# Two-layer modulated hybrid of attention and state-space mixers with squared-ReLU MLP

A Trainium2 kernel in Tile, and a series of changes to it. Each change is traced through the code, then its result is given.

The kernel runs two layers (`DEPTH = 2`) over 512 sequence and 256 context tokens, held as eight feature blocks of 128 partitions. Each layer normalises and modulates the blocks, projects them, runs the mixers `mla`, `swa`, `na` and `ssd`, projects out and applies a squared-ReLU MLP; a final norm writes `out`. The dense products split each operand into a float32r high part and a low remainder and accumulate three matmuls per block in PSUM. PSUM is divided into `ps_s`, two slots of two banks, and `ps_t`, four slots of one bank, which the vector and scalar engines evacuate. Generators interleave the phases in the code, and tracked tile dependencies together with the slot count of each tag order the engines.

## The inputs

The reference program's inputs, by name, type and shape:

~~~text
x: float32 [1, 512, 1024]
c: float32 [1, 1024]
ctx: float32 [1, 256, 1024]
c_ctx: float32 [1024]
w_mod: float32 [2, 1024, 6144]
b_mod: float32 [2, 6144]
g_norm1: float32 [2, 1024]
w_in: float32 [2, 1024, 2728]
na_rpb: float32 [2, 4, 15, 31]
swa_sink: float32 [2, 4]
mla_g_q: float32 [2, 256]
mla_g_kv: float32 [2, 128]
mla_w_uq: float32 [2, 256, 384]
mla_w_ukv: float32 [2, 128, 512]
ssd_conv_w: float32 [2, 5, 768]
ssd_conv_b: float32 [2, 768]
ssd_dt_bias: float32 [2, 2, 4]
ssd_a_log: float32 [2, 2, 4]
ssd_d: float32 [2, 4]
ssd_g_norm: float32 [2, 256]
w_out: float32 [2, 1024, 1024]
g_norm2: float32 [2, 1024]
w_mlp1: float32 [2, 1024, 4096]
w_mlp2: float32 [2, 4096, 1024]
g_final: float32 [1024]
~~~

## The kernel

This version passes the check below. Parts that the changes do not touch are left out, as marked.

~~~python
from contextlib import ExitStack
import concourse.bass as bass
import concourse.tile as tile
from concourse import mybir
from concourse._compat import with_exitstack
F32 = mybir.dt.float32
F32R = mybir.dt.float32r
I32 = mybir.dt.int32
AF = mybir.ActivationFunctionType
ALU = mybir.AluOpType
AX = mybir.AxisListType
P = 128
KD = 8
SEQ = 512
CTX = 256
T = SEQ + CTX
DEPTH = 2
EPS = 1e-6
BIG = 1e30
GW = 64
GH = 8
IN_BLOCKS = (
# ... lines 23 to 31 left out
BLK = {(g, i): n for n, (g, i, _) in enumerate(IN_BLOCKS)}
NB = 424
VEC = {}
_at = 0
for _n, _w in (("b_mod", 48), ("g1", 8), ("g2", 8), ("gf", 8), ("g_q", 2), ("g_kv", 1), ("conv_b", 6),
               ("conv_w", 30), ("ssd_g", 2), ("d_skip", 2), ("sink", 4), ("a_log", 8), ("dt_bias", 8)):
    VEC[_n] = (_at, _at + _w)
    _at += _w
NVEC = _at
NU = 39
OS, OM, ON, OD = 0, 2, 4, 6
REUSE = 3
NAHEAD = (2, 4)
PACE = (6, 4, 4)
CON = {}
_at = 0
for _n, _w in (("ident", 128), ("up", 128), ("lo", 128), ("perm_s", 128), ("perm_m", 128), ("band", 384),
               ("krc", 128), ("krs", 128), ("sel", 2)):
    CON[_n] = (_at, _at + _w)
    _at += _w
NCON = _at
@with_exitstack
def kernel_body(ctx: ExitStack, tc: tile.TileContext, D: dict, out: bass.AP, dbg=None):
    nc = tc.nc
    V = nc.vector
    A = nc.scalar
    G = nc.gpsimd
    PE = nc.tensor
    counter = [0]
    def nm(s):
        counter[0] += 1
        return f"{s}_{counter[0]}"
    cp = ctx.enter_context(tc.tile_pool(name="cp", bufs=1))
    wp = ctx.enter_context(tc.tile_pool(name="wp", bufs=3))
    up = ctx.enter_context(tc.tile_pool(name="up", bufs=NU))
    kp = ctx.enter_context(tc.tile_pool(name="kp", bufs=1))
    sp = ctx.enter_context(tc.tile_pool(name="sp", bufs=2))
    ps_s = ctx.enter_context(tc.tile_pool(name="ps_s", bufs=2, space=bass.MemoryType.PSUM))
    ps_t = ctx.enter_context(tc.tile_pool(name="ps_t", bufs=4, space=bass.MemoryType.PSUM))
    def unit(tag, name, dtype=F32):
        if tag == "u":
            return up.tile([P, T], dtype, tag="u", name=name)
        return kp.tile([P, 776], dtype, tag=tag, name=name, bufs={"pr": 4, "pT": 3, "q": 3}[tag])
    def pss():
        return ps_s.tile([P, 1024], F32, tag="s", name=nm("pS"))
    def pst():
        return ps_t.tile([P, 512], F32, tag="t", name=nm("pt"))
    con = cp.tile([P, NCON], F32, tag="con", name="con")
    G.dma_start(con, D["con"])
    cv = {k: con[:, a:b] for k, (a, b) in CON.items()}
    ident = cv["ident"]
    ones = cp.tile([P, P], F32, tag="ones", name="ones")
    V.memset(ones, 1.0)
    zeros = cp.tile([P, 256], F32, tag="zeros", name="zeros")
    V.memset(zeros, 0.0)
    vecs = []
    for l in range(DEPTH):
        t = cp.tile([P, NVEC], F32, tag=f"vec{l}", name=f"vec{l}")
        G.dma_start(t, D["vec"][l])
        vecs.append({k: t[:, a:b] for k, (a, b) in VEC.items()})
        vecs[l]["conv"] = t[:, VEC["conv_b"][0]:VEC["conv_w"][1]]
    craw = cp.tile([P, KD, 2], F32, tag="craw", name="craw")
    nc.sync.dma_start(craw, D["cT"])
    cact = cp.tile([P, KD, 32], F32, tag="cact", name="cact")
    V.memset(cact, 0.0)
    cth = cp.tile([P, KD, 2], F32, tag="cth", name="cth")
# ... lines 98 to 100 left out
    mods = [cp.tile([P, 48, 2], F32, tag=f"mod{l}", name=f"mod{l}") for l in range(DEPTH)]
    gsc = [cp.tile([P, 2, KD, 2], F32, tag=f"gsc{l}", name=f"gsc{l}") for l in range(DEPTH)]
    def mod_steps(l):
        steps = []
        for grp in range(1 if l == 0 else 0, 3):
            box = {}
            for k in range(KD):
                def step(grp=grp, k=k, box=box):
                    if k == 0:
                        box["ps"] = pst()
                    ws = []
                    for hf in range(2):
                        w = wp.tile([P, 1024], F32, tag="wr", name=nm("wm"))
                        c0 = grp * 2048 + hf * 1024
                        nc.sync.dma_start(w, D["w_mod"][l, k * P:(k + 1) * P, c0:c0 + 1024])
                        ws.append(w)
                    for g in range(4):
                        PE.matmul(box["ps"][32 * g:32 * g + 32, :], cact[:, k, :],
                                  ws[g // 2][:, (g % 2) * 512:(g % 2) * 512 + 512],
                                  start=k == 0, stop=k == KD - 1)
                    if k == KD - 1:
                        m = unit("q", nm("msb"))
                        A.copy(m[:, 0:512], box["ps"])
                        pt = pst()
                        for t in range(4):
                            PE.transpose(pt[:, t * P:(t + 1) * P], m[:, t * P:(t + 1) * P], ident)
                        dst = mods[l][:, grp * 16:(grp + 1) * 16, :].rearrange("p (g t) r -> p t g r", t=4)
                        src = pt.rearrange("p (t g c) -> p t g c", t=4, c=32)[:, :, :, 0:2]
                        V.tensor_copy(dst, src)
                        mv = mods[l][:, grp * 16:(grp + 1) * 16, :]
                        b = vecs[l]["b_mod"][:, grp * 16:(grp + 1) * 16]
                        V.tensor_tensor(mv, mv, b[:, :, None].to_broadcast([P, 16, 2]), ALU.add)
                        if grp == 0:
                            V.tensor_scalar(gsc[l][:, 0], mods[l][:, 8:16, :], 1.0, None, ALU.add)
                            V.tensor_tensor(gsc[l][:, 0], gsc[l][:, 0],
                                            vecs[l]["g1"][:, :, None].to_broadcast([P, KD, 2]), ALU.mult)
                        if grp == 2:
                            V.tensor_scalar(gsc[l][:, 1], mods[l][:, 32:40, :], 1.0, None, ALU.add)
                            V.tensor_tensor(gsc[l][:, 1], gsc[l][:, 1],
                                            vecs[l]["g2"][:, :, None].to_broadcast([P, KD, 2]), ALU.mult)
                steps.append(step)
        return steps
    def split_w(raw, shape, pool, th, tl, bufs=None):
        kw = {"bufs": bufs} if bufs else {}
        wh = pool.tile(shape, F32R, tag=th, name=nm(th), **kw)
        wl = pool.tile(shape, F32R, tag=tl, name=nm(tl), **kw)
        A.copy(wh, raw)
        V.tensor_tensor(wl, raw, wh.bitcast(F32), ALU.subtract)
        return wh, wl
    def load_w(src, nk):
        raw = wp.tile([P, nk, P], F32, tag="wr", name=nm("wr"))
        nc.sync.dma_start(raw, src)
        return split_w(raw, [P, nk, P], wp, "wh", "wl")
    def segs_of(full):
        return [(0, 0, SEQ), (1, SEQ, CTX)] if full else [(0, 0, SEQ)]
    def dense(src, acts, segs, evac, ks=range(KD), w=None):
        k0, nk = min(ks), max(ks) - min(ks) + 1
        wh, wl = w or load_w(src[:, k0:k0 + nk, :], nk)
        for s, c0, n in segs:
            ps = pst()
            mm = [(wh, 0, k) for k in ks] + [(wl, 0, k) for k in ks] + [(wh, 1, k) for k in ks]
            for i, (w, a, k) in enumerate(mm):
                PE.matmul(ps[:, :n], w[:, k - k0, :], acts[k][a][:, c0:c0 + n],
                          start=i == 0, stop=i == len(mm) - 1)
            evac(s, c0, n, ps[:, :n])
        return wh, wl
    def merge(*gens):
        gens = [[g, 0, n] for g, n in gens]
        while gens:
            g = min(gens, key=lambda x: (x[1] + 0.5) / x[2])
            try:
                next(g[0])
                g[1] += 1
            except StopIteration:
                gens.remove(g)
    def rsqrt_small(y, ss, n, tag):
        u = sp.tile([P, n], F32, tag=tag + "u", name=nm("rsu"))
        V.tensor_scalar(y.bitcast(I32), ss.bitcast(I32), -0.5, 1597463007.0, ALU.mult, ALU.add)
        for _ in range(3):
            V.tensor_tensor(u, y, y, ALU.mult)
            V.scalar_tensor_tensor(u, u, -0.5, ss, ALU.mult, ALU.mult)
            V.scalar_tensor_tensor(y, u, 1.5, y, ALU.add, ALU.mult)
    def rstd_col(sq, width, n_feat):
        nt = width // P
        pst_ = pst()
        for t in range(nt):
            PE.matmul(pst_[:, t:t + 1], sq[:, t * P:(t + 1) * P], ones[:, 0:1], start=True, stop=True)
        ss = sp.tile([P, nt], F32, tag=f"ss{nt}", name=nm("ss"))
        V.tensor_scalar(ss, pst_[:, :nt], 1.0 / n_feat, EPS, ALU.mult, ALU.add)
        rs = sp.tile([P, nt], F32, tag=f"rs{nt}", name=nm("rs"))
        rsqrt_small(rs, ss, nt, f"r{nt}")
        return rs
    def bcast(rs, width):
        nt = width // P
        pb = pss() if width > 512 else pst()
        for t in range(nt):
            PE.matmul(pb[:, t * P:(t + 1) * P], rs[:, t:t + 1].to_broadcast([P, P]), ident, start=True, stop=True)
        return pb
    def rstd_bcast(sq, width, n_feat):
        return bcast(rstd_col(sq, width, n_feat), width)
    def norm_seg(h, c0, n, order, acts, gs=None, shift=None, r=0, final=None):
        cs = slice(c0, c0 + n)
        acc = None
        for d in order:
            q = unit("q", nm("sq"))
            A.activation(q[:, :n], h[d][:, cs], AF.Square)
            if acc is None:
                acc = q
            else:
                G.tensor_tensor(acc[:, :n], acc[:, :n], q[:, :n], ALU.add)
            yield
        rs = rstd_col(acc, n, 1024)
        yield
        pb = bcast(rs, n)
        yield
        if final is not None:
            for d in order:
                final(d, cs, pb[:, :n])
                yield
            return
        if not acts:
            acts.extend((unit("u", nm("ah"), F32R), unit("u", nm("al"), F32R)) for _ in range(KD))
        for d in range(KD):
            t = unit("pr", nm("xn"))
            V.scalar_tensor_tensor(t[:, :n], h[d][:, cs], gs[:, d, r:r + 1], pb[:, :n], ALU.mult, ALU.mult)
            A.activation(acts[d][0][:, cs], t[:, :n], AF.Identity, bias=shift[:, d, r:r + 1])
            V.scalar_tensor_tensor(acts[d][1][:, cs], t[:, :n], shift[:, d, r:r + 1],
                                   acts[d][0][:, cs].bitcast(F32), ALU.add, ALU.subtract)
            yield
    def split_o(o, W):
        ah = unit("u", nm("oh"), F32R)
        al = unit("u", nm("ol"), F32R)
        A.copy(ah[:, :W], o[:, :W])
        V.tensor_tensor(al[:, :W], o[:, :W], ah[:, :W].bitcast(F32), ALU.subtract)
        return ah, al
    def dump(name, a):
        if dbg is not None and name in dbg:
            nc.sync.dma_start(dbg[name], a)
    turn = [0.0, 0.7]
    def evac(dst, src):
        turn[0] += turn[1]
        if turn[0] >= 1.0:
            turn[0] -= 1.0
            A.copy(dst, src)
        else:
            V.tensor_copy(dst, src)
    anchors = []
    LAG = 3
    def behind(fn, lag=LAG):
        if len(anchors) >= lag:
            with tc.issue_after(anchors[-lag]):
                fn()
        else:
            fn()
    def attend(q, k, parts, sinks, vt, put, sgn=-1.0):
        tabs = any(t is not None for _, _, t in parts)
        nkt = sum(n for _, n, _ in parts) // P
        probs = []
        m2 = sp.tile([P, 2], F32, tag="m2", name=nm("m2"), bufs=4)
        s2 = sp.tile([P, 2], F32, tag="s2", name=nm("s2"), bufs=4)
        for a in range(2):
            ps = pss()
            pr = unit("pr", nm("pr"))
            at, off = [], 0
            for k0, n, tab in parts:
                base = 0 if off == 0 else 512
                for c in range(0, n, 512):
                    w = min(512, n - c)
                    PE.matmul(ps[:, base + c:base + c + w], q[a], k[a][:, k0 + c:k0 + c + w], start=True, stop=True)
                at.append((base, off, n, tab))
                off += n
            mcol = m2[:, a:a + 1]
            if tabs:
                first = BIG if sinks is None else sinks[a]
                for i, (base, o0, n, tab) in enumerate(reversed(at)):
                    V.tensor_tensor_reduce(pr[:, o0:o0 + n], ps[:, base:base + n],
                                           zeros[:, :n] if tab is None else tab[a], -sgn,
                                           first if i == 0 else m2x, ALU.add, ALU.min,
                                           mcol if i == len(at) - 1 else (m2x := sp.tile([P, 1], F32, tag="m2x", name=nm("mx"), bufs=4)))
                src = pr[:, :off]
            else:
                if sgn < 0:
                    V.tensor_reduce(mcol, ps[:, :off], AX.X, ALU.min)
                else:
                    V.tensor_reduce(mcol, ps[:, :off], AX.X, ALU.max, negate=True)
                if sinks is not None:
                    V.tensor_tensor(mcol, mcol, sinks[a], ALU.min)
                src = ps[:, :off]
            A.activation(pr[:, :off], src, AF.Exp, scale=-1.0 if tabs else sgn, bias=mcol, accum_out=s2[:, a:a + 1])
            if sinks is not None:
                e1 = sp.tile([P, 1], F32, tag="e1", name=nm("e1"), bufs=4)
                A.activation(e1, sinks[a], AF.Exp, scale=-1.0, bias=mcol)
                V.tensor_tensor(s2[:, a:a + 1], s2[:, a:a + 1], e1, ALU.add)
            V.reciprocal(s2[:, a:a + 1], s2[:, a:a + 1])
            A.activation(pr[:, :off], pr[:, :off], AF.Copy, scale=s2[:, a:a + 1])
            probs.append(pr)
        pts = []
        for a in range(2):
            pT = unit("pT", nm("pT"))
            for g0 in range(0, nkt, 4):
                n = min(4, nkt - g0)
                pt = pst()
                for i in range(n):
                    PE.transpose(pt[:, i * P:(i + 1) * P], probs[a][:, (g0 + i) * P:(g0 + i + 1) * P], ident)
                evac(pT[:, g0 * P:(g0 + n) * P], pt[:, :n * P])
            pts.append(pT)
        pv = pst()
        for t in range(nkt):
            for a in range(2):
                last_mm = PE.matmul(pv[64 * a:64 * a + 64, :P], vt(a, t), pts[a][:, t * P:(t + 1) * P],
                                    start=t == 0, stop=t == nkt - 1)
        anchors.append(last_mm.ins)
        put(pv[:, :P])
    dp = ctx.enter_context(tc.tile_pool(name="dp", bufs=1, space=bass.MemoryType.DRAM))
    h = []
    for d in range(KD):
        t = unit("u", nm("h"))
        nc.scalar.dma_start(t, D["hT"][d * P:(d + 1) * P, :])
        h.append(t)
    todo = mod_steps(0)
    def more(n=1):
        for _ in range(n):
            if todo:
                todo.pop(0)()
    hold_src = [D["hT"][d * P:(d + 1) * P, :] for d in range(KD)]
    acts = []
    def first_mod(d):
        ps = pst()
        for k in range(KD):
            if k % 3 == 0:
                w = unit("u", nm("wm"))
                nk = min(3, KD - k)
                nc.sync.dma_start(w[:, :nk * 256], D["w_mod0"][d, :, k:k + nk, :].rearrange("p k c -> p (k c)"))
            g = k % 4
            PE.matmul(ps[32 * g:32 * g + 32, 0:256], cact[:, k, :], w[:, (k % 3) * 256:(k % 3) * 256 + 256],
                      start=k < 4, stop=k >= 4)
        m = sp.tile([P, 256], F32, tag="msb", name=nm("msb"), bufs=1)
        A.copy(m, ps[:, 0:256])
        pt = pst()
        for i in range(2):
            PE.matmul(pt[:, 2 * i:2 * i + 2], m[:, i * P:(i + 1) * P], cv["sel"], start=True, stop=True)
        mv = mods[0][:, 0:16, :].rearrange("p (i d) r -> p i d r", i=2)[:, :, d, :]
        b = vecs[0]["b_mod"][:, 0:16].rearrange("p (i d) -> p i d", i=2)[:, :, d]
        V.tensor_tensor(mv, pt[:, 0:4].rearrange("p (i r) -> p i r", i=2), b[:, :, None].to_broadcast([P, 2, 2]),
                        ALU.add)
        V.tensor_scalar(gsc[0][:, 0, d, :], mods[0][:, 8 + d, :], 1.0, vecs[0]["g1"][:, d:d + 1], ALU.add, ALU.mult)
    def first_norm():
        first_mod(0)
        first_mod(1)
        pbs = unit("u", nm("pbs"))
        acc = None
        for d in range(KD):
            q = unit("q", nm("sq"))
            A.activation(q[:, :T], h[d], AF.Square)
            if acc is None:
                acc = q
            else:
                V.tensor_tensor(acc[:, :T], acc[:, :T], q[:, :T], ALU.add)
        rs = rstd_col(acc, T, 1024)
        first_mod(2)
        pb = bcast(rs, T)
        first_mod(3)
        A.copy(pbs[:, 0:SEQ], pb[:, 0:SEQ])
        V.tensor_copy(pbs[:, SEQ:T], pb[:, SEQ:T])
        acts.extend((unit("u", nm("ah"), F32R), unit("u", nm("al"), F32R)) for _ in range(KD))
        yield
        gs, shift = gsc[0][:, 0], mods[0][:, 0:8, :]
        for d in range(KD):
            if d + 4 < KD:
                first_mod(d + 4)
            for s, c0, n in segs_of(True):
                cs = slice(c0, c0 + n)
                t = unit("pr", nm("xn"))
                V.scalar_tensor_tensor(t[:, :n], h[d][:, cs], gs[:, d, s:s + 1], pbs[:, cs], ALU.mult, ALU.mult)
                A.activation(acts[d][0][:, cs], t[:, :n], AF.Identity, bias=shift[:, d, s:s + 1])
                V.scalar_tensor_tensor(acts[d][1][:, cs], t[:, :n], shift[:, d, s:s + 1],
                                       acts[d][0][:, cs].bitcast(F32), ALU.add, ALU.subtract)
            yield
    rest = first_norm()
    order = ExitStack()
    order.enter_context(tc.manual_schedule(engines={nc.sync.engine}))
    next(rest)
    def transition(block, norm, parts):
        w, before = {}, iter(())
        for pi, part in enumerate(parts):
            order = range(KD) if pi % 2 == 0 else range(KD - 1, -1, -1)
            now = norm(*part, order)
            for i, d in enumerate(order):
                w[d] = block(d, part, w[d] if pi and i < REUSE else None)
                for _ in range((0, 1, 0, 1, 1, 1, 2, 2)[i]):
                    next(before, None)
                if i:
                    next(now)
            for _ in before:
                pass
            next(now)
            before = now
        return before
    for l in range(DEPTH):
        last = l == DEPTH - 1
        vec = vecs[l]
        full = segs_of(True)
        segs = segs_of(not last)
        parts = [(0, 0, 256), (0, 256, 256)] if last else full
        fine = parts if last else [(0, 0, 256), (0, 256, 256), (1, SEQ, CTX)]
        WS = sum(n for _, _, n in segs)
        mod = mods[l]
        oacts = {}
        blocks = {}
        vs = []
        dk = kp.tile([P, 6, 40], F32, tag="dk", name=nm("dk"), bufs=1)
        def vtok(t, c0, n):
            return vs[t // 2][:, (t % 2) * 384 + c0:(t % 2) * 384 + c0 + n]
        two = [pss(), pss()]
        acc = [two[i // 2][:, (i % 2) * 512:(i % 2) * 512 + NB] for i in range(4)]
        slabs = []
        def slab(pc, tiles):
            for kk in range(2):
                k = 2 * pc + kk
                for t in tiles:
                    for x, (a, w) in enumerate(((0, 0), (0, 1), (1, 0))):
                        PE.matmul(acc[t], acts[k][a][:, t * P:(t + 1) * P], slabs[pc][w][:, kk, :],
                                  start=k == 0 and x == 0, stop=k == KD - 1 and x == 2)
        late = 2 if l else 0
        for pc in range(4):
            raw = wp.tile([P, 2, NB], F32, tag="wr", name=nm("br"))
            nc.sync.dma_start(raw, D["w_b"][l, pc])
            slabs.append(split_w(raw, [P, 2, NB], wp, "wh", "wl"))
            for _ in range(PACE[2] if l else 2):
                next(rest, None)
            slab(pc, range(4))
            if pc == late:
                for _ in rest if l else ():
                    pass
                acc.extend(pst()[:, :NB] for _ in range(2))
            if pc >= late:
                slab(pc - late, (4, 5))
        for pc in range(4 - late, 4):
            slab(pc, (4, 5))
        order.close()
        vs.extend(unit("u", nm("vs")) for _ in range(3))
        for t in range(6):
            evac(vtok(t, 0, 384), acc[t][:, 0:384])
            evac(dk[:, t, :], acc[t][:, 384:424])
        vscr = dp.tile([SEQ, 256], F32, tag=f"vscr{l}", name=nm("vscr"))
        for t in range(4):
            G.dma_start(vscr[t * P:(t + 1) * P, :], vtok(t, 0, 256))
        def in_proj(g, i, sg, fn):
            dense(D["w_a"][l, BLK[g, i]], acts, sg, fn)
            more()
        def copy_to(tile_, scale=None, permute=False):
            def fn(s, c0, n, ps):
                dst = tile_[:, c0:c0 + n]
                src = ps
                if permute and s == 0:
                    dst = tile_[:, 0:SEQ].rearrange("p (c r) -> p r c", r=GH)
                    src = ps.rearrange("p (r c) -> p r c", c=GW)
                if scale is None:
                    evac(dst, src)
                else:
                    A.activation(dst, src, AF.Copy, scale=scale)
            return fn
        def proj(g, i):
            blocks[g, i] = unit("u", nm(g))
            in_proj(g, i, segs if g in ("cq", "sq", "nq") else full,
                    copy_to(blocks[g, i], scale={"sq": -0.125, "nq": 0.125}.get(g), permute=g in ("nq", "nk")))
        def small(name):
            return kp.tile([P, 6, 8], F32, tag=name, name=nm(name))
# ... lines 469 to 471 left out
        def time_steps():
# ... lines 473 to 486 left out
            ea = sp.tile([P, 8], F32, tag="ea", name=nm("ea"))
# ... lines 488 to 501 left out
        hconv = sp.tile([P, 36], F32, tag="hconv", name=nm("hconv"))
        V.tensor_scalar(hconv, vec["conv"], 0.5, None, ALU.mult)
        def conv(i):
            sg = full if i < 4 else segs
            W = sum(n for _, _, n in sg)
# ... lines 507 to 509 left out
            def put(s, c0, n, ps):
                evac(raw[:, 2 + 4 * s + c0:2 + 4 * s + c0 + n], ps)
# ... lines 512 to 526 left out
        def gate_z(i):
            z = unit("u", nm("z"))
            th = unit("q", nm("zt"))
            def put(s, c0, n, ps):
                A.activation(th[:, c0:c0 + n], ps, AF.Tanh, scale=0.5)
                A.activation(z[:, c0:c0 + n], ps, AF.Copy, scale=0.5)
            in_proj("z", i, segs, put)
            V.scalar_tensor_tensor(z[:, :WS], th[:, :WS], 1.0, z[:, :WS], ALU.add, ALU.mult)
            zs[i] = z
        def ssd():
# ... lines 537 to 540 left out
            def piece():
                if not box:
                    su = unit("u", nm("st"))
                    box.extend(su[:, 256 * i:256 * i + 256] for i in range(3))
                return box.pop(0)
            def st(t, g, di, e):
                return S[t, g][:, (2 * di + e) * 64:(2 * di + e) * 64 + 64]
            for t in order_f:
# ... lines 549 to 553 left out
                bk = kp.tile([P, 256], F32, tag="btok", name=nm("btok"), bufs=2)
                A.copy(xk, pt[:, 0:256])
                V.tensor_copy(bk, pt[:, 256:512])
                xw = kp.tile([P, 2, 2, 2, 64], F32, tag="xw", name=nm("xw"))
# ... lines 558 to 580 left out
            for t in range(WS // P):
                cs = slice(t * P, (t + 1) * P)
                for g in range(2):
                    pc = pss()
                    BT, CT = xbcT[2 + g], xbcT[4 + g]
# ... lines 586 to 602 left out
                    cb = kp.tile([P, 2, P], F32, tag="cb", name=nm("cb"), bufs=2)
                    V.tensor_tensor(cb, con[:, CON["up"][0]:CON["lo"][1]].rearrange("p (d i) -> p d i", d=2),
                                    pc[:, None, 512:640].to_broadcast([P, 2, P]), ALU.mult)
                    wt = kp.tile([P, 2, P], F32, tag="wt", name=nm("wt"), bufs=2)
# ... lines 607 to 640 left out
        def mla():
# ... lines 642 to 669 left out
            krr = kp.tile([P, 6, 32], F32, tag="krr", name=nm("krr"))
            tk = kp.tile([P, 4, 32], F32, tag="tk", name=nm("tk"))
# ... lines 672 to 729 left out
                    def vt(a, t, b=b, j=j):
                        t, hd = t if j < 4 else 4 + t, 2 * b + a
                        return vm[t // 3][:, (t % 3) * 256 + hd * 64:(t % 3) * 256 + hd * 64 + 64]
# ... lines 733 to 750 left out
        def swa():
            nsink = sp.tile([P, 4], F32, tag="nsink", name=nm("nsink"))
            V.tensor_scalar(nsink, vec["sink"], -1.0, None, ALU.mult)
            for b in range(2):
# ... lines 755 to 766 left out
                    def vt(a, t, tiles=tiles):
                        return vtok(tiles[t], 256 + 64 * a, 64)
# ... lines 769 to 773 left out
                dump(f"ob{l}{b}", os_[:, :WS])
                oacts[OS + b] = split_o(os_, WS)
        vnu = []
        def vnap(j, c0, n):
            if not vnu:
                vnu.extend(unit("u", nm("vnap")) for _ in range(2))
                for i in range(4):
                    G.dma_start(vnap(i, 0, 256), vscr.rearrange("(r j c) f -> j c r f", r=8, j=4)[i])
            return vnu[j // 2][:, (j % 2) * 256 + c0:(j % 2) * 256 + c0 + n]
        tabs = {}
        def na_tables(b):
            for i, (c0, n) in enumerate(((0, 768), (768, 512), (1280, 512))):
                tt = unit("u", nm("tab"))
                nc.sync.dma_start(tt[:, :n], D["na_tab"][l, b, :, c0:c0 + n])
                tabs[b, i] = tt[:, :n].rearrange("p (a k) -> p a k", a=2)
                yield
        def na():
            for b in range(2):
                on = unit("u", nm("on"))
                for j in range(WS // P):
                    cs = slice(j * P, (j + 1) * P)
                    lo_, hi_ = max(j - 1, 0), min(j + 1, 3)
                    nb = (hi_ - lo_ + 1) * P
                    if j < 4:
                        tt = tabs[b, (1, 0, 0, 2)[j]]
                        part = [(lo_ * P, nb, [tt[:, a] for a in range(2)]), (SEQ, CTX, None)]
                        tiles = list(range(lo_, hi_ + 1)) + [4, 5]
                    else:
                        part, tiles = [(SEQ, CTX, None)], [4, 5]
                    def vt(a, t, b=b, tiles=tiles):
                        c0 = (2 * b + a) * 64
                        return vnap(tiles[t], c0, 64) if tiles[t] < 4 else vtok(tiles[t], c0, 64)
                    def put(ps, on=on, j=j, cs=cs):
                        if j < 4:
                            dst = on[:, 0:SEQ].rearrange("p (r c) -> p c r", c=GW)[:, 16 * j:16 * j + 16, :]
                            evac(dst, ps.rearrange("p (c r) -> p c r", r=GH))
                        else:
                            evac(on[:, cs], ps)
                    attend([blocks["nq", b][64 * a:64 * a + 64, cs] for a in range(2)],
                           [blocks["nk", b][64 * a:64 * a + 64] for a in range(2)], part, None, vt, put, sgn=1.0)
                    yield
                dump(f"oa{l}{b}", on[:, :WS])
                oacts[ON + b] = split_o(on, WS)
        def calls(*fns):
            for f in fns:
                behind(f)
                yield
        KA, KB = (0, 1, 2, 3), (4, 5, 6, 7)
        h = [None] * KD
        hold = hold_src
        def out_block(d, part, s, c0, n, ks, w=None):
            if h[d] is None:
                h[d] = unit("u", nm("h"))
            src = h[d][:, c0:c0 + n]
            if part == 0:
                old = unit("pT", nm("old"))
                nc.sync.dma_start(old[:, :n], hold[d][:, c0:c0 + n])
                src = old[:, :n]
            def add(s, c0, n, ps):
                V.scalar_tensor_tensor(h[d][:, c0:c0 + n], ps, mod[:, 16 + d, s:s + 1], src, ALU.mult, ALU.add)
            return dense(D["w_out"][l, d], oacts, [(s, c0, n)], add, ks, w)
        def pj(*keys):
            return [lambda k=k: proj(*k) for k in keys]
        na_ = 2 * WS // P
        latent = mla()
        proj("ckv", 0)
        proj("cq", 0)
        next(latent)
        proj("cq", 1)
        next(latent)
        next(latent)
        time_steps()
        proj("sq", 0)
        next(latent)
        rope = [lambda: next(roped) for _ in range(3)]
        roped = swa_rope()
        merge((latent, 4 + na_),
              (calls(*pj(("sq", 1), ("sk", 0)), *rope, *pj(("nq", 0), ("nk", 0), ("nq", 1), ("nk", 1))), 9))
        merge((swa(), na_),
              (calls(*[lambda i=i: conv(i) for i in range(6)], lambda: gate_z(0), lambda: gate_z(1)), 8))
        if l == 0:
            more(len(todo))
        for b in range(2):
            for _ in na_tables(b):
                pass
        vnap(0, 0, 64)
        outa = [lambda d=d, p=p: out_block(d, 0, *p, KA) for p in parts for d in range(KD)]
        merge((ssd(), 10 + na_), (na(), na_), (calls(*outa), 18))
        nacts = []
        def norm2(s, c0, n, order):
            return norm_seg(h, c0, n, order, nacts, gsc[l][:, 1], mod[:, 24:32, :], s)
        rest = transition(lambda d, p, w: out_block(d, 1, *p, KB, w), norm2, fine)
        if not last:
            todo = mod_steps(l + 1)
            hscr = dp.tile([KD * P, SEQ], F32, tag="hscr", name=nm("hscr"))
            hold_src = [hscr[d * P:(d + 1) * P, :] for d in range(KD)]
        def up_block(qd, f, sg, out=None, w=None):
            hh, hl = out or (unit("u", nm("hh"), F32R), unit("pT" if f == KD - 1 else "u", nm("hl"), F32R))
            def act(s, c0, n, ps):
                r, r2 = unit("q", nm("r")), unit("pr", nm("r2"))
                A.activation(r[:, :n], ps, AF.Relu)
                A.activation(hh[:, c0:c0 + n], r[:, :n], AF.Square)
                V.tensor_tensor(r2[:, :n], r[:, :n], r[:, :n], ALU.mult)
                V.tensor_tensor(hl[:, c0:c0 + n], r2[:, :n], hh[:, c0:c0 + n].bitcast(F32), ALU.subtract)
            w = dense(D["w_mlp1"][l, qd * KD + f], nacts, sg, act, w=w)
            return (hh, hl), w
        def down_block(qd, d, hid, sg, w=None):
            def add(s, c0, n, ps):
                V.scalar_tensor_tensor(h[d][:, c0:c0 + n], ps, mod[:, 40 + d, s:s + 1], h[d][:, c0:c0 + n],
                                       ALU.mult, ALU.add)
            w = dense(D["w_mlp2"][l, qd, d], hid, sg, add, w=w)
            if qd == 3 and not last and sg[0][0] == 0:
                cs = slice(sg[0][1], sg[0][1] + sg[0][2])
                nc.scalar.dma_start(hold_src[d][:, cs], h[d][:, cs])
            return w
        for qd in range(4):
            hid = []
            if qd == 0:
                ahead = []
                for f in range(NAHEAD[l]):
                    ahead.append(up_block(qd, f, parts[:1]))
                    for _ in range(PACE[l]):
                        next(rest, None)
                for _ in rest:
                    pass
                for f, (o, w) in enumerate(ahead):
                    hid.append(up_block(qd, f, parts[1:], o, w if len(ahead) < 3 else None)[0])
            while len(hid) < KD:
                hid.append(up_block(qd, len(hid), segs)[0])
                more()
            if qd < 3:
                for d in range(KD):
                    down_block(qd, d, hid, segs)
        more(len(todo))
        acts = []
        if last:
            def final(d, cs, pb):
                o = unit("q", nm("fin"))
                n = cs.stop - cs.start
                V.scalar_tensor_tensor(o[:, :n], h[d][:, cs], vec["gf"][:, d:d + 1], pb, ALU.mult, ALU.mult)
                nc.sync.dma_start(out[d * P:(d + 1) * P, cs], o[:, :n])
            def norm1(s, c0, n, order):
                return norm_seg(h, c0, n, order, None, final=final)
        else:
            def norm1(s, c0, n, order):
                return norm_seg(h, c0, n, order, acts, gsc[l + 1][:, 0], mods[l + 1][:, 0:8, :], s)
        rest = transition(lambda d, p, w: down_block(3, d, hid, [p], w), norm1, fine)
    for _ in rest:
        pass
def _layout(inp):
    import numpy as np
    f = np.float32
    c_ = np.ascontiguousarray
    g = {k: np.asarray(v) for k, v in inp.items()}
    D = {}
    D["hT"] = c_(np.concatenate([g["x"][0].T, g["ctx"][0].T], axis=1))
    cc = np.stack([g["c"][0], g["c_ctx"]], axis=1)
    D["cT"] = c_(cc.reshape(KD, P, 2).transpose(1, 0, 2))
# ... lines 932 to 937 left out
    for n, i, c0 in IN_BLOCKS:
        cols.append(sq[128 * i:128 * i + 128] if n == "sq" else np.arange(c0, c0 + 128))
    wa = w_in[:, :, np.concatenate(cols)].reshape(DEPTH, KD, P, len(IN_BLOCKS), P)
    D["w_a"] = c_(wa.transpose(0, 3, 2, 1, 4))
    bc = np.concatenate([np.arange(512, 768), np.arange(1152, 1280), np.arange(2720, 2728), np.arange(1664, 1696)])
    wb = w_in[:, :, bc].reshape(DEPTH, 4, 2, P, NB)
    D["w_b"] = c_(wb.transpose(0, 1, 3, 2, 4))
    uq = np.concatenate([np.arange(96 * h, 96 * h + 64) for h in range(4)] +
# ... lines 946 to 950 left out
    rows = np.concatenate([np.arange(256 + 64 * h, 256 + 64 * h + 64) for h in (0, 2, 1, 3)] +
                          [np.arange(512, 768), np.arange(0, 256), np.arange(768, 1024)])
    wo = g["w_out"][:, rows, :].reshape(DEPTH, KD, P, KD, P)
    D["w_out"] = c_(wo.transpose(0, 3, 2, 1, 4))
    D["w_mlp1"] = c_(g["w_mlp1"].reshape(DEPTH, KD, P, 32, P).transpose(0, 3, 2, 1, 4))
    D["w_mlp2"] = c_(g["w_mlp2"].reshape(DEPTH, 4, KD, P, KD, P).transpose(0, 1, 4, 3, 2, 5))
    vec = np.zeros((DEPTH, P, NVEC), f)
    def put(l, name, a):
        lo, hi = VEC[name]
        vec[l, :, lo:hi] = a
# ... lines 961 to 976 left out
    def cput(name, a):
        lo, hi = CON[name]
        con[:, lo:hi] = a
# ... lines 980 to 990 left out
    def rope(dim):
        nf = dim // 4
        inv = (1.0 / (f(10000.0) ** (np.arange(nf, dtype=f) / f(nf)))).astype(f)
        tok = np.arange(SEQ)
        pos = np.stack([(tok // GW).astype(f), (tok % GW).astype(f)])
        d = np.arange(dim)
        half, w = d // (dim // 2), d % (dim // 2)
        ang = pos[half].astype(f) * inv[w % nf][:, None]
        return np.cos(ang).astype(f), (np.sin(ang) * np.where(w < nf, -1, 1)[:, None]).astype(f)
    c, s = rope(64)
    D["rope_s"] = c_(np.stack([np.tile(c, (2, 1)), np.tile(s, (2, 1))], axis=1))
    c, s = rope(32)
    D["rope_m"] = c_(np.stack([np.tile(c, (4, 1)), np.tile(s, (4, 1))], axis=1))
# ... lines 1004 to 1018 left out
def kernel(**inputs):
# ... lines 1020 to 1025 left out
    D = {k: nc.dram_tensor(f"in_{k}_dram", a.shape, F32, kind="ExternalInput").ap() for k, a in arrays.items()}
    out = nc.dram_tensor("out_0_dram", (1024, SEQ), F32, kind="ExternalOutput").ap()
# ... lines 1028 to 1032 left out
~~~

## The check

Each version is built for the chip and then run in the instruction-level simulator with its race detector on. The run must end, and the outputs must be finite and agree with the reference within bounds. A version can fail by a data race (a PSUM bank conflict among them), a semaphore race, a deadlock, NaN or inf, wrong values, a read of memory that it has not written, or a refusal by the build. The simulator fills memory that was never written with NaN and refuses most reads of bytes that still belong to an earlier tile. Tile gives a tile its slot at its first write; tiles of one tag take their slots in the order in which the code first writes them, while other ready work may be reordered; a deadlock over slots is found when the kernel is built.

## Change 1, to the kernel above

~~~diff
--- before.py
+++ after.py
@@ -41,6 +41,9 @@
 NU = 39
 OS, OM, ON, OD = 0, 2, 4, 6
 REUSE = 3
+WARM = (0,)
+FM = 4
+FB = 1
 NAHEAD = (2, 4)
 PACE = (6, 4, 4)
 CON = {}
@@ -258,17 +261,18 @@
         probs = []
         m2 = sp.tile([P, 2], F32, tag="m2", name=nm("m2"), bufs=4)
         s2 = sp.tile([P, 2], F32, tag="s2", name=nm("s2"), bufs=4)
+        at, off = [], 0
+        for k0, n, tab in parts:
+            at.append((0 if off == 0 else 512, off, n, tab))
+            off += n
+        pss2 = [pss(), pss()]
+        mms = [(base + c, k0 + c, min(512, n - c)) for (base, _, n, _), (k0, _, _) in zip(at, parts)
+               for c in range(0, n, 512)]
+        for to, k0, w in mms:
+            for a in range(2):
+                PE.matmul(pss2[a][:, to:to + w], q[a], k[a][:, k0:k0 + w], start=True, stop=True)
         for a in range(2):
-            ps = pss()
-            pr = unit("pr", nm("pr"))
-            at, off = [], 0
-            for k0, n, tab in parts:
-                base = 0 if off == 0 else 512
-                for c in range(0, n, 512):
-                    w = min(512, n - c)
-                    PE.matmul(ps[:, base + c:base + c + w], q[a], k[a][:, k0 + c:k0 + c + w], start=True, stop=True)
-                at.append((base, off, n, tab))
-                off += n
+            ps, pr = pss2[a], unit("pr", nm("pr"))
             mcol = m2[:, a:a + 1]
             if tabs:
                 first = BIG if sinks is None else sinks[a]
@@ -313,9 +317,10 @@
         put(pv[:, :P])
     dp = ctx.enter_context(tc.tile_pool(name="dp", bufs=1, space=bass.MemoryType.DRAM))
     h = []
+    HQ = (nc.sync, nc.scalar)
     for d in range(KD):
         t = unit("u", nm("h"))
-        nc.scalar.dma_start(t, D["hT"][d * P:(d + 1) * P, :])
+        HQ[d % len(HQ)].dma_start(t, D["hT"][d * P:(d + 1) * P, :])
         h.append(t)
     todo = mod_steps(0)
     def more(n=1):
@@ -324,6 +329,10 @@
                 todo.pop(0)()
     hold_src = [D["hT"][d * P:(d + 1) * P, :] for d in range(KD)]
     acts = []
+    def warm(n):
+        ps = pst()
+        for _ in range(n):
+            PE.matmul(ps[:, 0:256], ones, zeros, start=True, stop=True)
     def first_mod(d):
         ps = pst()
         for k in range(KD):
@@ -345,10 +354,9 @@
                         ALU.add)
         V.tensor_scalar(gsc[0][:, 0, d, :], mods[0][:, 8 + d, :], 1.0, vecs[0]["g1"][:, d:d + 1], ALU.add, ALU.mult)
     def first_norm():
-        first_mod(0)
-        first_mod(1)
         pbs = unit("u", nm("pbs"))
         acc = None
+        warm(WARM[0])
         for d in range(KD):
             q = unit("q", nm("sq"))
             A.activation(q[:, :T], h[d], AF.Square)
@@ -357,17 +365,18 @@
             else:
                 V.tensor_tensor(acc[:, :T], acc[:, :T], q[:, :T], ALU.add)
         rs = rstd_col(acc, T, 1024)
-        first_mod(2)
+        first_mod(0)
         pb = bcast(rs, T)
-        first_mod(3)
+        for d in range(1, FM):
+            first_mod(d)
         A.copy(pbs[:, 0:SEQ], pb[:, 0:SEQ])
         V.tensor_copy(pbs[:, SEQ:T], pb[:, SEQ:T])
         acts.extend((unit("u", nm("ah"), F32R), unit("u", nm("al"), F32R)) for _ in range(KD))
         yield
         gs, shift = gsc[0][:, 0], mods[0][:, 0:8, :]
         for d in range(KD):
-            if d + 4 < KD:
-                first_mod(d + 4)
+            if FB and d + FM < KD:
+                first_mod(d + FM)
             for s, c0, n in segs_of(True):
                 cs = slice(c0, c0 + n)
                 t = unit("pr", nm("xn"))
@@ -375,6 +384,8 @@
                 A.activation(acts[d][0][:, cs], t[:, :n], AF.Identity, bias=shift[:, d, s:s + 1])
                 V.scalar_tensor_tensor(acts[d][1][:, cs], t[:, :n], shift[:, d, s:s + 1],
                                        acts[d][0][:, cs].bitcast(F32), ALU.add, ALU.subtract)
+            if not FB and d + FM < KD:
+                first_mod(d + FM)
             yield
     rest = first_norm()
     order = ExitStack()
~~~

The change issues both heads' score matmuls in `attend` into two `pss()` tiles before either softmax, splits the first `h` loads over two queues, adds `warm`, and moves `first_mod(0)` and `first_mod(1)` after the statistics. Two things are to be checked: whether the two `ps_s` slots can serve both `pss2` tiles at once, and whether every `first_mod(d)` writes `mods[0]` and `gsc[0]` before block `d` is normalised.

`ps_s` has `bufs=2`, and `pss2 = [pss(), pss()]` asks for two tiles. The loop over `mms` writes both, so one `attend` fills both slots. Their readers are the reductions on `V` and, without tables, the `AF.Exp` activation on `A`; these write `pr`, `mcol` and `s2`, all in SBUF. The transposes and `pv` use `pst()`. Between the first score matmul and the last read of `pss2[1]` no third "s" tile is requested, so two slots serve the pair and both come free afterwards.

`first_norm` calls `first_mod(0)` and then `range(1, FM)`, blocks 1, 2 and 3, before its first `yield`. In the block loop `FB and d + FM < KD` holds for `d` 0 to 3 and runs blocks 4 to 7, four trips ahead. Each call writes `mods[0]` at `d` and `8 + d` and writes `gsc[0][:, 0, d, :]`. The reads `gs[:, d, s:s + 1]` and `shift[:, d, s:s + 1]` stand later, so tracked dependencies order them. `warm(WARM[0])` loops zero times, and its unwritten `ps` takes no slot.

Verdict: it passes the check.

Result: the version passed the check.

## Change 2, to the kernel above

~~~diff
--- before.py
+++ after.py
@@ -40,7 +40,6 @@
 NVEC = _at
 NU = 39
 OS, OM, ON, OD = 0, 2, 4, 6
-REUSE = 3
 NAHEAD = (2, 4)
 PACE = (6, 4, 4)
 CON = {}
@@ -198,23 +197,23 @@
         return pb
     def rstd_bcast(sq, width, n_feat):
         return bcast(rstd_col(sq, width, n_feat), width)
-    def norm_seg(h, c0, n, order, acts, gs=None, shift=None, r=0, final=None):
+    def norm_seg(h, c0, n, acts, gs=None, shift=None, r=0, final=None):
         cs = slice(c0, c0 + n)
         acc = None
-        for d in order:
+        for d in range(KD):
             q = unit("q", nm("sq"))
             A.activation(q[:, :n], h[d][:, cs], AF.Square)
             if acc is None:
                 acc = q
             else:
-                G.tensor_tensor(acc[:, :n], acc[:, :n], q[:, :n], ALU.add)
+                V.tensor_tensor(acc[:, :n], acc[:, :n], q[:, :n], ALU.add)
             yield
         rs = rstd_col(acc, n, 1024)
         yield
         pb = bcast(rs, n)
         yield
         if final is not None:
-            for d in order:
+            for d in range(KD):
                 final(d, cs, pb[:, :n])
                 yield
             return
@@ -381,28 +380,28 @@
     order.enter_context(tc.manual_schedule(engines={nc.sync.engine}))
     next(rest)
     def transition(block, norm, parts):
-        w, before = {}, iter(())
-        for pi, part in enumerate(parts):
-            order = range(KD) if pi % 2 == 0 else range(KD - 1, -1, -1)
-            now = norm(*part, order)
-            for i, d in enumerate(order):
-                w[d] = block(d, part, w[d] if pi and i < REUSE else None)
-                for _ in range((0, 1, 0, 1, 1, 1, 2, 2)[i]):
-                    next(before, None)
-                if i:
-                    next(now)
-            for _ in before:
-                pass
-            next(now)
-            before = now
-        return before
+        n0, n1 = norm(*parts[0]), norm(*parts[1])
+        for d in range(KD):
+            block(d, parts[0])
+            if d:
+                next(n0)
+        next(n0)
+        for d in range(KD):
+            block(d, parts[1])
+            for _ in range((1, 1, 1, 1, 1, 1, 2, 2)[d]):
+                next(n0)
+            if d:
+                next(n1)
+        for _ in n0:
+            pass
+        next(n1)
+        return n1
     for l in range(DEPTH):
         last = l == DEPTH - 1
         vec = vecs[l]
         full = segs_of(True)
         segs = segs_of(not last)
         parts = [(0, 0, 256), (0, 256, 256)] if last else full
-        fine = parts if last else [(0, 0, 256), (0, 256, 256), (1, SEQ, CTX)]
         WS = sum(n for _, _, n in segs)
         mod = mods[l]
         oacts = {}
@@ -821,7 +820,7 @@
         KA, KB = (0, 1, 2, 3), (4, 5, 6, 7)
         h = [None] * KD
         hold = hold_src
-        def out_block(d, part, s, c0, n, ks, w=None):
+        def out_block(d, part, s, c0, n, ks):
             if h[d] is None:
                 h[d] = unit("u", nm("h"))
             src = h[d][:, c0:c0 + n]
@@ -831,7 +830,7 @@
                 src = old[:, :n]
             def add(s, c0, n, ps):
                 V.scalar_tensor_tensor(h[d][:, c0:c0 + n], ps, mod[:, 16 + d, s:s + 1], src, ALU.mult, ALU.add)
-            return dense(D["w_out"][l, d], oacts, [(s, c0, n)], add, ks, w)
+            dense(D["w_out"][l, d], oacts, [(s, c0, n)], add, ks)
         def pj(*keys):
             return [lambda k=k: proj(*k) for k in keys]
         na_ = 2 * WS // P
@@ -860,9 +859,9 @@
         outa = [lambda d=d, p=p: out_block(d, 0, *p, KA) for p in parts for d in range(KD)]
         merge((ssd(), 10 + na_), (na(), na_), (calls(*outa), 18))
         nacts = []
-        def norm2(s, c0, n, order):
-            return norm_seg(h, c0, n, order, nacts, gsc[l][:, 1], mod[:, 24:32, :], s)
-        rest = transition(lambda d, p, w: out_block(d, 1, *p, KB, w), norm2, fine)
+        def norm2(s, c0, n):
+            return norm_seg(h, c0, n, nacts, gsc[l][:, 1], mod[:, 24:32, :], s)
+        rest = transition(lambda d, p: out_block(d, 1, *p, KB), norm2, parts)
         if not last:
             todo = mod_steps(l + 1)
             hscr = dp.tile([KD * P, SEQ], F32, tag="hscr", name=nm("hscr"))
@@ -877,15 +876,13 @@
                 V.tensor_tensor(hl[:, c0:c0 + n], r2[:, :n], hh[:, c0:c0 + n].bitcast(F32), ALU.subtract)
             w = dense(D["w_mlp1"][l, qd * KD + f], nacts, sg, act, w=w)
             return (hh, hl), w
-        def down_block(qd, d, hid, sg, w=None):
+        def down_block(qd, d, hid, sg):
             def add(s, c0, n, ps):
                 V.scalar_tensor_tensor(h[d][:, c0:c0 + n], ps, mod[:, 40 + d, s:s + 1], h[d][:, c0:c0 + n],
                                        ALU.mult, ALU.add)
-            w = dense(D["w_mlp2"][l, qd, d], hid, sg, add, w=w)
-            if qd == 3 and not last and sg[0][0] == 0:
-                cs = slice(sg[0][1], sg[0][1] + sg[0][2])
-                nc.scalar.dma_start(hold_src[d][:, cs], h[d][:, cs])
-            return w
+            dense(D["w_mlp2"][l, qd, d], hid, sg, add)
+            if qd == 3 and not last and sg[0][1] == 0:
+                nc.scalar.dma_start(hold_src[d], h[d][:, 0:SEQ])
         for qd in range(4):
             hid = []
             if qd == 0:
@@ -912,12 +909,12 @@
                 n = cs.stop - cs.start
                 V.scalar_tensor_tensor(o[:, :n], h[d][:, cs], vec["gf"][:, d:d + 1], pb, ALU.mult, ALU.mult)
                 nc.sync.dma_start(out[d * P:(d + 1) * P, cs], o[:, :n])
-            def norm1(s, c0, n, order):
-                return norm_seg(h, c0, n, order, None, final=final)
+            def norm1(s, c0, n):
+                return norm_seg(h, c0, n, None, final=final)
         else:
-            def norm1(s, c0, n, order):
-                return norm_seg(h, c0, n, order, acts, gsc[l + 1][:, 0], mods[l + 1][:, 0:8, :], s)
-        rest = transition(lambda d, p, w: down_block(3, d, hid, [p], w), norm1, fine)
+            def norm1(s, c0, n):
+                return norm_seg(h, c0, n, acts, gsc[l + 1][:, 0], mods[l + 1][:, 0:8, :], s)
+        rest = transition(lambda d, p: down_block(3, d, hid, [p]), norm1, parts)
     for _ in rest:
         pass
 def _layout(inp):
~~~

The change drops weight reuse and alternating order from `transition`, which now interleaves two norm generators over `parts`, moves the norm's sum to the vector engine, and stores each `hscr` block in one DMA. Two things are to be checked: whether the bare `next(n0)` and `next(n1)` calls never outrun the generators' yields, and whether `h[d][:, 0:SEQ]` is complete when `down_block` stores it to `hold_src[d]`.

`norm_seg` yields once per squared block, once after `rstd_col`, once after `bcast` and once per normalised block: 8 + 1 + 1 + 8 = 18. The first loop of `transition` calls `next(n0)` for `d` 1 to 7, and one call follows it, 8 in all. The counts `(1, 1, 1, 1, 1, 1, 2, 2)` sum to 10, so `n0` gets 18 calls for 18 yields and no bare call ends it. `n1` gets 7 + 1 = 8, and its remainder goes through `next(rest, None)` and `for _ in rest`. For i from 1 to 8, call number i squares block i − 1 after that block was computed, so it reads finished columns.

`down_block` covers all of `segs` for `qd` 0 to 2. At `qd == 3` with `not last`, `parts` is `full`, whose first entry is `(0, 0, SEQ)`. Its `dense` call adds the last term to columns 0 to 511 before the store line, and `sg[0][1] == 0` admits only that part. The DMA reads `h[d][:, 0:SEQ]` behind `add`'s tracked write, so the block it stores is complete.

Verdict: it passes the check.

Result: the version passed the check.

## Change 3, on top of change 1

~~~diff
--- before.py
+++ after.py
@@ -69,8 +69,8 @@
     up = ctx.enter_context(tc.tile_pool(name="up", bufs=NU))
     kp = ctx.enter_context(tc.tile_pool(name="kp", bufs=1))
     sp = ctx.enter_context(tc.tile_pool(name="sp", bufs=2))
-    ps_s = ctx.enter_context(tc.tile_pool(name="ps_s", bufs=2, space=bass.MemoryType.PSUM))
-    ps_t = ctx.enter_context(tc.tile_pool(name="ps_t", bufs=4, space=bass.MemoryType.PSUM))
+    ps_s = ctx.enter_context(tc.tile_pool(name="ps_s", bufs=1, space=bass.MemoryType.PSUM))
+    ps_t = ctx.enter_context(tc.tile_pool(name="ps_t", bufs=2, space=bass.MemoryType.PSUM))
     def unit(tag, name, dtype=F32):
         if tag == "u":
             return up.tile([P, T], dtype, tag="u", name=name)
@@ -265,7 +265,11 @@
         for k0, n, tab in parts:
             at.append((0 if off == 0 else 512, off, n, tab))
             off += n
-        pss2 = [pss(), pss()]
+        if k[0].shape[0] == 64:
+            two = ps_s.tile([P, 2048], F32, tag="s2", name=nm("pS2"), bufs=1)
+            pss2 = [two[:, 0:1024], two[:, 1024:2048]]
+        else:
+            pss2 = [pss(), pss()]
         mms = [(base + c, k0 + c, min(512, n - c)) for (base, _, n, _), (k0, _, _) in zip(at, parts)
                for c in range(0, n, 512)]
         for to, k0, w in mms:
@@ -422,8 +426,8 @@
         dk = kp.tile([P, 6, 40], F32, tag="dk", name=nm("dk"), bufs=1)
         def vtok(t, c0, n):
             return vs[t // 2][:, (t % 2) * 384 + c0:(t % 2) * 384 + c0 + n]
-        two = [pss(), pss()]
-        acc = [two[i // 2][:, (i % 2) * 512:(i % 2) * 512 + NB] for i in range(4)]
+        two = [pss(), pst(), pst()]
+        acc = [two[0][:, :NB], two[0][:, 512:512 + NB], two[1][:, :NB], two[2][:, :NB]]
         slabs = []
         def slab(pc, tiles):
             for kk in range(2):
~~~

The change cuts `ps_s` to one slot and `ps_t` to two, gives 64-row `attend` calls a four-bank "s2" tile, and moves `acc[2]` and `acc[3]` into `pst()` tiles. Two things are to be checked: whether the other `attend` calls can write two `pss()` tiles through one slot, and whether `acc[4]` and `acc[5]` can obtain `ps_t` slots without waiting on work that needs them.

`na` passes `blocks["nk", b][64 * a:64 * a + 64]`, 64 rows, and gets both halves of one "s2" tile. On the `else` branch two tiles share one "s" slot. Head 0's tile needs only its own matmuls, which as ready work may be reordered ahead of head 1's, and its readers on `V` and `A`, so it can be released before head 1's is written. `attend` closes no circle.

`acc[2]` and `acc[3]` are `two[1]` and `two[2]`, both "t" tiles, and `slab(0, range(4))` writes them first: two of two slots. At `l == 0`, `late` is 0, so at `pc` 0 `slab(0, (4, 5))` must write `acc[4]`, a third "t" tile. `acc[2]` and `acc[3]` are freed only by the `evac` calls after `slab(3, range(4))`, which reads `slabs[3]`. That is the fourth "wh" tile in a pool of `bufs=3`, whose slots hold `slabs` 0 to 2. `slabs[0]` is freed only after `slab(0, (4, 5))` has read it. So `acc[4]` waits for `acc[2]`, `acc[2]` for `slabs[3]`, `slabs[3]` for `slabs[0]`, and `slabs[0]` for `acc[4]`: the build cannot place the tiles.

Verdict: it deadlocks.

Result: the version deadlocked.

~~~text
DeadlockException: Deadlock detected!
Tile pt_87_371 (needed by I-373, InstMatmult from kernel.py::437) is waiting for a slot of tag 't' of pool 'ps_t' (bufs=2); all of that tag's slots are held by pt_66_279, pt_67_280.
Tile wh_116_547 (needed by I-549, InstTensorCopy from kernel.py::150) is waiting for a slot of tag 'wh' of pool 'wp' (bufs=3); all of that tag's slots are held by wh_109_489, wh_69_283, wh_90_387.
Tile wm_145_698 (needed by I-699, InstDMACopy from kernel.py::118) is waiting for a slot of tag 'wr' of pool 'wp' (bufs=3); all of that tag's slots are held by br_115_545, wm_144_696, wr_138_637.
If the tiles on a line above must be live at the same time, raise bufs= for their tag or give some of them another tag.
  line 1043, in kernel: with _tile.TileContext(nc) as tc:
~~~

## Change 4, on top of change 1

This one passes the check and is taken as given; some later changes start from it.

~~~diff
--- before.py
+++ after.py
@@ -69,14 +69,14 @@
     up = ctx.enter_context(tc.tile_pool(name="up", bufs=NU))
     kp = ctx.enter_context(tc.tile_pool(name="kp", bufs=1))
     sp = ctx.enter_context(tc.tile_pool(name="sp", bufs=2))
-    ps_s = ctx.enter_context(tc.tile_pool(name="ps_s", bufs=2, space=bass.MemoryType.PSUM))
+    ps_s = ctx.enter_context(tc.tile_pool(name="ps_s", bufs=1, space=bass.MemoryType.PSUM))
     ps_t = ctx.enter_context(tc.tile_pool(name="ps_t", bufs=4, space=bass.MemoryType.PSUM))
     def unit(tag, name, dtype=F32):
         if tag == "u":
             return up.tile([P, T], dtype, tag="u", name=name)
         return kp.tile([P, 776], dtype, tag=tag, name=name, bufs={"pr": 4, "pT": 3, "q": 3}[tag])
     def pss():
-        return ps_s.tile([P, 1024], F32, tag="s", name=nm("pS"))
+        return ps_s.tile([P, 2048], F32, tag="s", name=nm("pS"))[:, 0:1024]
     def pst():
         return ps_t.tile([P, 512], F32, tag="t", name=nm("pt"))
     con = cp.tile([P, NCON], F32, tag="con", name="con")
@@ -265,7 +265,8 @@
         for k0, n, tab in parts:
             at.append((0 if off == 0 else 512, off, n, tab))
             off += n
-        pss2 = [pss(), pss()]
+        two = ps_s.tile([P, 2048], F32, tag="s", name=nm("pS2"))
+        pss2 = [two[:, 0:1024], two[:, 1024:2048]]
         mms = [(base + c, k0 + c, min(512, n - c)) for (base, _, n, _), (k0, _, _) in zip(at, parts)
                for c in range(0, n, 512)]
         for to, k0, w in mms:
@@ -422,8 +423,8 @@
         dk = kp.tile([P, 6, 40], F32, tag="dk", name=nm("dk"), bufs=1)
         def vtok(t, c0, n):
             return vs[t // 2][:, (t % 2) * 384 + c0:(t % 2) * 384 + c0 + n]
-        two = [pss(), pss()]
-        acc = [two[i // 2][:, (i % 2) * 512:(i % 2) * 512 + NB] for i in range(4)]
+        two = [ps_s.tile([P, 2048], F32, tag="s", name=nm("pB"))]
+        acc = [two[0][:, 512 * i:512 * i + NB] for i in range(4)]
         slabs = []
         def slab(pc, tiles):
             for kk in range(2):
~~~

## Change 5, on top of change 2

~~~diff
--- before.py
+++ after.py
@@ -40,6 +40,10 @@
 NVEC = _at
 NU = 39
 OS, OM, ON, OD = 0, 2, 4, 6
+REUSE = 3
+WARM = (0,)
+FM = 4
+FB = 1
 NAHEAD = (2, 4)
 PACE = (6, 4, 4)
 CON = {}
@@ -65,7 +69,7 @@
     up = ctx.enter_context(tc.tile_pool(name="up", bufs=NU))
     kp = ctx.enter_context(tc.tile_pool(name="kp", bufs=1))
     sp = ctx.enter_context(tc.tile_pool(name="sp", bufs=2))
-    ps_s = ctx.enter_context(tc.tile_pool(name="ps_s", bufs=2, space=bass.MemoryType.PSUM))
+    ps_s = ctx.enter_context(tc.tile_pool(name="ps_s", bufs=1, space=bass.MemoryType.PSUM))
     ps_t = ctx.enter_context(tc.tile_pool(name="ps_t", bufs=4, space=bass.MemoryType.PSUM))
     def unit(tag, name, dtype=F32):
         if tag == "u":
~~~

The change adds the constants `REUSE`, `WARM`, `FM` and `FB` and lowers `ps_s` from two buffers to one. Two things are to be checked: whether both tiles of `two = [pss(), pss()]` can accumulate in the slab phase, given the three buffers of `wh` and `wl`, and whether each `pss()` tile in `attend` is released without needing the next one.

`two = [pss(), pss()]` puts `acc[0]` and `acc[1]` in the first "s" tile and `acc[2]` and `acc[3]` in the second. `slab(0, range(4))` writes the first tile at `t` 0, which takes the only slot, and needs the second at `t` 2. The first tile is freed by the `evac` calls on `acc[0]` and `acc[1]`, which need `slab(3, range(4))`.

Running ahead with the matmuls of `t` 0 and 1 does not get there. `slab(3, range(4))` reads `slabs[3]`, the fourth "wh" and "wl" pair, while `wp` gives each tag three slots, held by `slabs` 0, 1 and 2. `slabs[0]` cannot be freed until `t` 2 and 3 of `slab(0, range(4))` have read it, and those matmuls write the second "s" tile. So that tile waits for the first, the first for `slabs[3]`, `slabs[3]` for `slabs[0]`, and `slabs[0]` for the second tile.

In `attend`, each `ps` is read by `V` and `A` with nothing from the other head, so its slot comes free alone. The circle is in the slab phase, and the build stops there.

Verdict: it deadlocks.

Result: the version deadlocked.

~~~text
DeadlockException: Deadlock detected!
Tile pS_65_278 (needed by I-351, InstMatmult from kernel.py::425) is waiting for a slot of tag 's' of pool 'ps_s' (bufs=1); all of that tag's slots are held by pS_64_277.
Tile wh_114_545 (needed by I-547, InstTensorCopy from kernel.py::150) is waiting for a slot of tag 'wh' of pool 'wp' (bufs=3); all of that tag's slots are held by wh_107_487, wh_67_281, wh_88_385.
Tile wm_143_696 (needed by I-697, InstDMACopy from kernel.py::118) is waiting for a slot of tag 'wr' of pool 'wp' (bufs=3); all of that tag's slots are held by br_113_543, wm_142_694, wr_136_635.
If the tiles on a line above must be live at the same time, raise bufs= for their tag or give some of them another tag.
  line 1029, in kernel: with _tile.TileContext(nc) as tc:
~~~

## Change 6, on top of change 4

~~~diff
--- before.py
+++ after.py
@@ -70,7 +70,7 @@
     kp = ctx.enter_context(tc.tile_pool(name="kp", bufs=1))
     sp = ctx.enter_context(tc.tile_pool(name="sp", bufs=2))
     ps_s = ctx.enter_context(tc.tile_pool(name="ps_s", bufs=1, space=bass.MemoryType.PSUM))
-    ps_t = ctx.enter_context(tc.tile_pool(name="ps_t", bufs=4, space=bass.MemoryType.PSUM))
+    ps_t = ctx.enter_context(tc.tile_pool(name="ps_t", bufs=2, space=bass.MemoryType.PSUM))
     def unit(tag, name, dtype=F32):
         if tag == "u":
             return up.tile([P, T], dtype, tag="u", name=name)
~~~

The change lowers `ps_t` from four buffers to two and leaves the single four-bank `ps_s` slot as it is. Two things are to be checked: whether a `mod_steps` accumulator in `box["ps"]` leaves enough "t" slots for the work interleaved with it, and whether the `first_mod` calls during the slab phase can obtain "t" slots while `acc[4]` and `acc[5]` are accumulating.

`box["ps"]` is one "t" tile, open from `k == 0` to `k == KD - 1`, eight steps. Steps are popped by `more()`, which `in_proj` calls after the slab phase. One slot then remains; the `pt` groups of `attend` are each moved to `pT` by `evac`, and `pv` follows them, so that printed work needs one slot at a time. This accumulator is not in play when the slabs run.

At `l == 0`, `late` is 0. At `pc` 0 two trips of `rest` run `first_mod(4)` and `first_mod(5)`; then `slab(0, (4, 5))` writes `acc[4]` and `acc[5]`, which hold both "t" slots. They are freed by `evac` after `slab(3, (4, 5))`. At `pc` 1 the next trip calls `first_mod(6)`, whose `ps = pst()` finds two of two slots taken. `slab(3, (4, 5))` reads `acts[6]` and `acts[7]`, and block 6 of `first_norm` needs the `gsc[0]` and `mods[0]` entries that `first_mod(6)` writes. So `ps` waits for `acc[4]` or `acc[5]`, these for `acts[6]`, and `acts[6]` for `ps`: a deadlock.

Verdict: it deadlocks.

Result: the version deadlocked.

~~~text
DeadlockException: Deadlock detected!
Tile pt_90_389 (needed by I-392, InstMatmult from kernel.py::345) is waiting for a slot of tag 't' of pool 'ps_t' (bufs=2); all of that tag's slots are held by pt_85_369, pt_86_370.
Tile wm_151_763 (needed by I-764, InstDMACopy from kernel.py::118) is waiting for a slot of tag 'wr' of pool 'wp' (bufs=3); all of that tag's slots are held by wm_142_694, wm_143_696, wm_150_761.
If the tiles on a line above must be live at the same time, raise bufs= for their tag or give some of them another tag.
  line 1040, in kernel: with _tile.TileContext(nc) as tc:
~~~

## Change 7, on top of change 4

~~~diff
--- before.py
+++ after.py
@@ -210,14 +210,14 @@
             if acc is None:
                 acc = q
             else:
-                G.tensor_tensor(acc[:, :n], acc[:, :n], q[:, :n], ALU.add)
+                V.tensor_tensor(acc[:, :n], acc[:, :n], q[:, :n], ALU.add)
             yield
         rs = rstd_col(acc, n, 1024)
         yield
         pb = bcast(rs, n)
         yield
         if final is not None:
-            for d in order:
+            for d in range(KD):
                 final(d, cs, pb[:, :n])
                 yield
             return
@@ -261,19 +261,17 @@
         probs = []
         m2 = sp.tile([P, 2], F32, tag="m2", name=nm("m2"), bufs=4)
         s2 = sp.tile([P, 2], F32, tag="s2", name=nm("s2"), bufs=4)
-        at, off = [], 0
-        for k0, n, tab in parts:
-            at.append((0 if off == 0 else 512, off, n, tab))
-            off += n
-        two = ps_s.tile([P, 2048], F32, tag="s", name=nm("pS2"))
-        pss2 = [two[:, 0:1024], two[:, 1024:2048]]
-        mms = [(base + c, k0 + c, min(512, n - c)) for (base, _, n, _), (k0, _, _) in zip(at, parts)
-               for c in range(0, n, 512)]
-        for to, k0, w in mms:
-            for a in range(2):
-                PE.matmul(pss2[a][:, to:to + w], q[a], k[a][:, k0:k0 + w], start=True, stop=True)
         for a in range(2):
-            ps, pr = pss2[a], unit("pr", nm("pr"))
+            ps = pss()
+            pr = unit("pr", nm("pr"))
+            at, off = [], 0
+            for k0, n, tab in parts:
+                base = 0 if off == 0 else 512
+                for c in range(0, n, 512):
+                    w = min(512, n - c)
+                    PE.matmul(ps[:, base + c:base + c + w], q[a], k[a][:, k0 + c:k0 + c + w], start=True, stop=True)
+                at.append((base, off, n, tab))
+                off += n
             mcol = m2[:, a:a + 1]
             if tabs:
                 first = BIG if sinks is None else sinks[a]
~~~

The change returns `attend` to one `pss()` tile per head, moves the sum in `norm_seg` to the vector engine, and runs `final` over `range(KD)` instead of `order`. Two things are to be checked: whether the first head's tile can release the single "s" slot without waiting on the second head's, and whether every `h[d][:, cs]` is complete before `final` reads it in the new order.

`ps = pss()` is taken once per head, and the pool has one "s" slot. Head 0's matmuls read `q[0]` and `k[0]`. The reductions on `V` and, without tables, `AF.Exp` on `A` then read `ps` and write `pr`, `mcol` and `s2[:, 0:1]` in SBUF. No line of that chain reads anything of head 1, and the transposes start from `probs` and use `pst()`. Head 0's slot is therefore released by its own readers, and head 1's first matmul takes it next.

`transition` advances `now` after blocks 1 to 7 of an order and once after its loop, eight calls, which cover the eight squares in `order`. `rstd_col` and `bcast` take two more, so `final` runs only after all eight `block` calls for that part. While it runs for columns 0 to 255, the second part's `down_block` calls write columns 256 to 511. Every `h[d][:, cs]` is complete for any `d`, and `range(KD)` visits each once. The sum on `V` keeps its operands, and tracked dependencies still order it after each square.

Verdict: it passes the check.

Result: the version passed the check.

## Change 8, on top of change 1

~~~diff
--- before.py
+++ after.py
@@ -365,18 +365,17 @@
             else:
                 V.tensor_tensor(acc[:, :T], acc[:, :T], q[:, :T], ALU.add)
         rs = rstd_col(acc, T, 1024)
-        first_mod(0)
+        first_mod(2)
         pb = bcast(rs, T)
-        for d in range(1, FM):
-            first_mod(d)
+        first_mod(3)
         A.copy(pbs[:, 0:SEQ], pb[:, 0:SEQ])
         V.tensor_copy(pbs[:, SEQ:T], pb[:, SEQ:T])
         acts.extend((unit("u", nm("ah"), F32R), unit("u", nm("al"), F32R)) for _ in range(KD))
         yield
         gs, shift = gsc[0][:, 0], mods[0][:, 0:8, :]
         for d in range(KD):
-            if FB and d + FM < KD:
-                first_mod(d + FM)
+            if d + 4 < KD:
+                first_mod(d + 4)
             for s, c0, n in segs_of(True):
                 cs = slice(c0, c0 + n)
                 t = unit("pr", nm("xn"))
~~~

The change replaces the `first_mod` calls around `bcast` in `first_norm` with `first_mod(2)` and `first_mod(3)`, and fixes the lookahead in the block loop at four. Two things are to be checked: whether the entries of `mods[0]` and `gsc[0]` for all eight blocks are written before the loop reads them, and whether the remaining `first_mod(d)` under `not FB` stays inactive.

`first_norm` now calls `first_mod(2)` and `first_mod(3)` before its first `yield`, and the loop's `d + 4 < KD` adds blocks 4 to 7 for `d` 0 to 3. A call with `d` writes `mods[0]` at `d` and `8 + d` and writes `gsc[0][:, 0, d, :]`. The version it starts from has no calls for blocks 0 and 1 at the head of the function, so six blocks are covered. `mod_steps(0)` does not cover the others: `range(1 if l == 0 else 0, 3)` skips `grp` 0, and of `gsc[0]` its `grp` 2 step writes only `gsc[0][:, 1]`.

At `d` 0 the loop runs `first_mod(4)` and then `V.scalar_tensor_tensor` with `gs[:, d, s:s + 1]`, which is `gsc[0][:, 0, 0, 0:1]`, an entry never written. The same gap in `mods[0]` is met later, because the activation with `bias=shift[:, d, s:s + 1]` needs the `t` which that instruction produces.

`FB` is 1, so `not FB and d + FM < KD` is false on all eight trips and its call stays inactive. The read of `gsc[0]` for block 0 meets memory that was never written.

Verdict: it reads memory that it has not written, or goes out of bounds.

Result: the version read memory that it had not written, or went out of bounds.

~~~text
RuntimeError: Attempt to read data for sbuf tensor gsc0_96 (id: 16) accessed memory that's uninitialized
~~~
